# A change to a kernel

A Trainium2 kernel in Tile. Each change is traced through the code before it is run; then its result is given, and at the end why.

## The inputs

From the reference program:

~~~python
D_MODEL = 2048
BATCH = 1
SEQ = 512
DEPTH = 1
GDN_HEADS = 8
GDN_HEAD_DIM = 128
GDN_CONV = 4
GDN_CHUNK = 64
GDN_QK = GDN_HEADS * GDN_HEAD_DIM
GDN_V = GDN_HEADS * GDN_HEAD_DIM
GDN_CONV_CH = 2 * GDN_QK + GDN_V
MLA_HEADS = 8
QK_NOPE = 128
QK_ROPE = 64
V_HEAD = 128
Q_LORA = 512
KV_LORA = 512
ROPE_THETA = 10000.0
Q_BLOCK = 128
MAX_POS_OFFSET = 1024
MIX_WIDTH = GDN_V + MLA_HEADS * V_HEAD
D_FF = ((8 * D_MODEL + 3 * 256 - 1) // (3 * 256)) * 256
EPS = 1e-6
IN_WIDTH = GDN_CONV_CH + GDN_V + 2 * GDN_HEADS + Q_LORA + KV_LORA + QK_ROPE
IN_SPLITS = (
    GDN_CONV_CH,
    GDN_CONV_CH + GDN_V,
    GDN_CONV_CH + GDN_V + GDN_HEADS,
    GDN_CONV_CH + GDN_V + 2 * GDN_HEADS,
    GDN_CONV_CH + GDN_V + 2 * GDN_HEADS + Q_LORA,
    GDN_CONV_CH + GDN_V + 2 * GDN_HEADS + Q_LORA + KV_LORA,
)
kernel_name = "hymba_gdn_mla_swiglu_layer"
_drawn_inputs = setup_inputs
def setup_inputs(seed: int = 0) -> dict:
    key = jax.random.key(seed)
    ks = jax.random.split(key, 20)
    L = DEPTH
    f32 = jnp.float32
    def nrm(k, shape, fan_in):
        return jax.random.normal(k, shape, f32) * fan_in ** -0.5
    def gain(k, shape):
        return 1.0 + 0.02 * jax.random.normal(k, shape, f32)
    x = jax.random.normal(ks[0], (BATCH, SEQ, D_MODEL), f32)
    offsets = jax.random.randint(ks[1], (BATCH, 1), 0, MAX_POS_OFFSET, dtype=jnp.int32)
    positions = offsets + jnp.arange(SEQ, dtype=jnp.int32)[None, :]
    attn_norm_w = gain(ks[2], (L, D_MODEL))
    w_in = nrm(ks[3], (L, D_MODEL, IN_WIDTH), D_MODEL)
    conv_w = nrm(ks[4], (L, GDN_CONV, GDN_CONV_CH), GDN_CONV)
    a_log = jnp.log(jax.random.uniform(ks[5], (L, GDN_HEADS), f32, 1.0, 16.0))
    dt = jnp.exp(jax.random.uniform(ks[6], (L, GDN_HEADS), f32, math.log(1e-3), math.log(1e-1)))
    dt_bias = dt + jnp.log(-jnp.expm1(-dt))
    gdn_norm_w = gain(ks[7], (L, GDN_HEAD_DIM))
    q_norm_w = gain(ks[8], (L, Q_LORA))
    w_uq = nrm(ks[9], (L, Q_LORA, MLA_HEADS * (QK_NOPE + QK_ROPE)), Q_LORA)
    kv_norm_w = gain(ks[10], (L, KV_LORA))
    w_ukv = nrm(ks[11], (L, KV_LORA, MLA_HEADS * (QK_NOPE + V_HEAD)), KV_LORA)
    mla_out_norm_w = gain(ks[12], (L, V_HEAD))
    w_out = nrm(ks[13], (L, MIX_WIDTH, D_MODEL), MIX_WIDTH)
    ffn_norm_w = gain(ks[14], (L, D_MODEL))
    w_gate = nrm(ks[15], (L, D_MODEL, D_FF), D_MODEL)
    w_up = nrm(ks[16], (L, D_MODEL, D_FF), D_MODEL)
    w_down = nrm(ks[17], (L, D_FF, D_MODEL), D_FF)
    final_norm_w = gain(ks[18], (D_MODEL,))
    return {"x": x, "positions": positions, "attn_norm_w": attn_norm_w, "w_in": w_in,
            "conv_w": conv_w, "a_log": a_log, "dt_bias": dt_bias, "gdn_norm_w": gdn_norm_w,
            "q_norm_w": q_norm_w, "w_uq": w_uq, "kv_norm_w": kv_norm_w, "w_ukv": w_ukv,
            "mla_out_norm_w": mla_out_norm_w, "w_out": w_out, "ffn_norm_w": ffn_norm_w,
            "w_gate": w_gate, "w_up": w_up, "w_down": w_down, "final_norm_w": final_norm_w}
def setup_inputs(seed=0):
    import zlib
    import numpy as np
    out = dict(_drawn_inputs(seed))
    spreads = {}
    factors = {'gdn_norm_w': 7.977,
     'q_norm_w': 5.173,
     'kv_norm_w': 3.342,
     'mla_out_norm_w': 5.109,
     'ffn_norm_w': 4.606,
     'final_norm_w': 2.835}
    for name, (base, spread) in spreads.items():
        noise = np.random.default_rng([zlib.crc32(name.encode()), seed]).standard_normal(out[name].shape)
        drawn = base * np.exp(spread * noise) if base else spread * noise
        out[name] = __import__('jax').numpy.asarray(drawn.astype(out[name].dtype))
    for name, factor in factors.items():
        out[name] = (out[name] * factor).astype(out[name].dtype)
    return out
~~~

## The kernel

This version passes the check below. Parts that the changes do not touch are left out, as marked.

~~~python
import math
from contextlib import ExitStack
import numpy as np
import concourse.bass as bass
import concourse.tile as tile
from concourse import mybir
from concourse._compat import with_exitstack
F32 = mybir.dt.float32
F32R = mybir.dt.float32r
I32 = mybir.dt.int32
AF = mybir.ActivationFunctionType
ALU = mybir.AluOpType
AX = mybir.AxisListType
PSUM = bass.MemoryType.PSUM
P = 128
S = 512
D = 2048
NT = S // P
KD = D // P
NH = 8
DFF = 5632
NFF = DFF // P
EPS = 1e-6
ROPE_THETA = 10000.0
IN_W = 5200
# ... lines 26 to 29 left out
SCALE = 192.0 ** -0.5
ORDER = "0ppp0p1ppp01p1"
LAST = "0ppp0p1ppp01ppp1"
BASE = 16
NB = P // BASE
LEVELS = (16, 32, 64)
NEG = -1.0e30
HALF = P // 2
H = S // 2
C_UP, C_ONE, C_CAUS = (i * P for i in range(3))
C_LV = 3 * P
C_FREQ = C_LV + (len(LEVELS) - 1) * HALF
C_SGN = C_FREQ + 1
C_BLK = C_SGN + 1
C_ROW = C_BLK + NB
C_N = C_ROW + BASE
TWO_PI = 2.0 * math.pi
def _pieces():
    out, rest = [], TWO_PI
    for k in range(3):
        e = math.floor(math.log2(rest))
        q = 2.0 ** (e - 8)
        c = math.floor(rest / q) * q
        out.append(c)
        rest -= c
    out.append(float(np.float32(rest)))
    return out
PI_PARTS = _pieces()
# ... lines 58 to 75 left out
def layer_kernel(ctx: ExitStack, tc: tile.TileContext, x, positions, w_in, a_log, dt_bias, w_uq, w_ukv,
                 w_out, w_gate, w_up, w_down, final_norm_w, first, consts, out):
    nc = tc.nc
    const = ctx.enter_context(tc.tile_pool(name="const", bufs=1))
    wp = ctx.enter_context(tc.tile_pool(name="wp", bufs=3))
    ps = {}
    ps_stack = ctx.enter_context(ExitStack())
    def banks(**tags):
        ps_stack.close()
        ps.clear()
        for tag, n in tags.items():
            ps[tag] = ps_stack.enter_context(tc.tile_pool(name="ps_" + tag, bufs=n, space=PSUM, reuse_waits="tile"))
    def pbank(tag):
        return ps[tag].tile([P, S], F32, name=tag, tag=tag)
    def acc():
        return pbank("acc")
    def bank():
        return pbank("bank")
    banks(acc=4, bank=4)
    raws = {"pool": wp, "bufs": 2}
    def load_w(src, k, n, dst=None):
        raw = raws["pool"].tile([P, 1024], F32, name="raw", tag="raw", bufs=raws["bufs"])
        if dst is None:
            hi = wp.tile([P, 1024], F32R, name="whi", tag="whi")
            lo = wp.tile([P, 1024], F32R, name="wlo", tag="wlo")
        else:
            hi, lo = dst
        v = raw[:, :k * n].rearrange("p (k n) -> p k n", k=k)
        off = 0
        for part in (src if isinstance(src, list) else [src]):
            if len(part.shape) == 4:
                w = part.shape[2] * part.shape[3]
                v4 = v[:, :, off:off + w].rearrange("p k (a n) -> p k a n", a=part.shape[2])
                for j in range(k):
                    nc.sync.dma_start(v4[:, j], part[:, j])
            else:
                w = part.shape[2]
                nc.sync.dma_start(v[:, :, off:off + w], part)
            off += w
        nc.scalar.copy(hi[:, :k * n], raw[:, :k * n])
        nc.vector.tensor_tensor(out=lo[:, :k * n], in0=raw[:, :k * n],
                                in1=hi[:, :k * n].bitcast(F32), op=ALU.subtract)
        return (hi[:, :k * n].rearrange("p (k n) -> p k n", k=k),
                lo[:, :k * n].rearrange("p (k n) -> p k n", k=k))
    def mm3(ps, lh, ll, rh, rl, start, stop, further=False):
        nc.tensor.matmul(ps, lhsT=lh, rhs=rh, start=start, stop=False, skip_group_check=further)
        nc.tensor.matmul(ps, lhsT=lh, rhs=rl, start=False, stop=False, skip_group_check=further)
        nc.tensor.matmul(ps, lhsT=ll, rhs=rh, start=False, stop=stop, skip_group_check=further)
    def mm(ps, l, r, start=True, stop=True):
        nc.tensor.matmul(ps, lhsT=l, rhs=r, start=start, stop=stop)
    cst = const.tile([P, C_N], F32, name="cst")
    fst = const.tile([P, P], F32, name="fst")
    hn = const.tile([P, 4, NH], F32, name="hn")
    vec = const.tile([P, 2, P], F32, name="vec")
    rbc = const.tile([P, S], F32, name="rbc")
    nhalf = const.tile([P, 8], F32, name="nhalf")
# ... lines 132 to 135 left out
    def over_tiles(ap):
        return ap.rearrange("p (o c) -> p o c", o=1).broadcast_to([P, NT, ap.shape[1]])
    def rsq(out_ap, in_ap):
        nc.gpsimd.tensor_tensor(out=out_ap, in0=in_ap, in1=nhalf[:, :in_ap.shape[1]], op=ALU.pow)
# ... lines 140 to 142 left out
    w_out_v = w_out.rearrange("(k p) n -> p k n", p=P)
    wg_v = w_gate.rearrange("(k p) n -> p k n", p=P)
    wu_v = w_up.rearrange("(k p) n -> p k n", p=P)
    wd_v = w_down.rearrange("(k p) n -> p k n", p=P)
# ... lines 147 to 150 left out
    def pool(stack, name, bufs=1, side=None):
        return stack.enter_context(tc.tile_pool(name=name, bufs=bufs, side=side, reuse_waits="tile"))
    pool(right, "edge", side="right").tile([P, 32], F32, name="edge")
    hT_stack = right.enter_context(ExitStack())
    hpool = pool(hT_stack, "hT", side="right")
    hh = hpool.tile([P, KD, S], F32R, name="hh")
    hl = hpool.tile([P, KD, S], F32R, name="hl")
    xv = x.rearrange("(t p) d -> p t d", p=P)
    ssx = const.tile([P, NT, 20], F32, name="ssx")[:, :, 0:D // H]
    st4 = const.tile([P, 8], F32, name="st4")
    rstd = const.tile([P, NT], F32, name="rstd")
# ... lines 162 to 164 left out
    rows = xp.tile([P, 2, P], F32, name="rows", tag="rows", bufs=1)
# ... lines 166 to 170 left out
    xc = [xp.tile([P, NT, S], F32, name="xc", tag="xc") for _ in range(4)]
    for c in range(4):
        for o, n in ((0, 256), (256, 256)) if c == 0 else ((0, S),):
            nc.sync.dma_start(xc[c][:, :, o:o + n], xv[:, :, c * S + o:c * S + o + n])
        if c < 3:
            pre.append(load_w(w_in_v[:, 4 * c:4 * c + 4, 0:256], 4, 256))
    nc.sync.dma_start(cst, consts)
    vp = bank()
    nc.tensor.transpose(vp[:, P:P + 42], rows[0:42, 1, :], ident[0:42, 0:42])
    nc.vector.tensor_copy(vec[:, 1, 0:42], vp[:, P:P + 42])
    for k in range(KD):
# ... lines 182 to 187 left out
        nc.vector.scalar_tensor_tensor(out=hl[:, k, :], in0=tp, scalar=wk,
                                       in1=hh[:, k, :].bitcast(F32), op0=ALU.mult, op1=ALU.subtract)
    vp = bank()
    nc.tensor.transpose(vp[:, 0:96], rows[0:96, 0, :], ident[0:96, 0:96])
    nc.vector.tensor_copy(vec[:, 0, 0:96], vp[:, 0:96])
    for c in range(4):
        for t4 in range(NT):
            jx = xp.tile([P, S], F32, name="jx", tag="jx", bufs=1)
# ... lines 196 to 200 left out
    def rows_of(pl_, col, dst, tag, bufs=1, spare=0):
        dg = pl_.tile([P, S + spare], F32, name="dg", tag=tag, bufs=bufs)
        dg = dg[:, 0:S].rearrange("p (t c) -> p t c", t=NT)
        rp = bank()
        for t4 in range(NT):
            nc.vector.tensor_scalar(out=dg[:, t4, :], in0=ident, scalar1=col[:, t4:t4 + 1], scalar2=None,
                                    op0=ALU.mult)
            mm(rp[:, t4 * P:(t4 + 1) * P], ones, dg[:, t4, :])
        if dst is not None:
            nc.vector.tensor_copy(dst, rp)
        return rp
    rows_of(xp, rstd, rbc, "dg")
    rstd2 = const.tile([P, NT], F32, name="rstd2")
# ... lines 214 to 222 left out
    mixg = pool(mix_stack, "mixg").tile([P, NH, S], F32, name="mixg")
    mla_left = left.enter_context(ExitStack())
    cp = pool(mla_left, "cp")
    cqh = cp.tile([P, NT, S], F32R, name="cqh")
    cql = cp.tile([P, NT, S], F32R, name="cql")
    cosT = cp.tile([P, S], F32, name="cosT")
    sinT = cp.tile([P, S], F32, name="sinT")
    kr = [cp.tile([P, S], F32R, name=f"kr{f}") for f in range(2)]
    gd_stack = left.enter_context(ExitStack())
    gd = pool(gd_stack, "gd", bufs=2)
    dram = gd_stack.enter_context(tc.tile_pool(name="dram", bufs=2, space=bass.MemoryType.DRAM))
    def t4view(ap):
        return ap.rearrange("p (t c) -> p t c", t=NT)
    def split(dst_h, dst_l, src, w=None):
        if w is None:
            nc.scalar.copy(dst_h, src)
            nc.vector.tensor_tensor(out=dst_l, in0=src, in1=dst_h.bitcast(F32), op=ALU.subtract)
        else:
            nc.scalar.mul(dst_h, src, w)
            nc.vector.scalar_tensor_tensor(out=dst_l, in0=src, scalar=w, in1=dst_h.bitcast(F32),
                                           op0=ALU.mult, op1=ALU.subtract)
    def rotate(src, his, los, t1, t2):
        nc.vector.tensor_tensor(out=t1, in0=src, in1=cosT, op=ALU.mult)
        for b in range(4):
            o, i = slice(b * 32, b * 32 + 32), slice((b ^ 1) * 32, (b ^ 1) * 32 + 32)
            nc.vector.tensor_tensor(out=t2[o], in0=src[i], in1=sinT[i], op=ALU.mult)
        nc.gpsimd.tensor_tensor(out=t1, in0=t1, in1=t2, op=ALU.add)
        for f in range(2):
            split(his[f], los[f], t1[64 * f:64 * f + 64])
    def row(name, bufs=2):
        return gd.tile([P, S], F32, name="s_" + name, tag=name, bufs=bufs)
    ba = gd.tile([P, NT, 16], F32, name="ba", tag="ba", bufs=1)
    def narrow():
        a = acc()
        for kk in range(2):
            ks = slice(8 * kk, 8 * kk + 8)
            wh, wl = load_w([w_in_v[:, ks, KR0:KR0 + 64], w_in_v[:, ks, BA0:BA0 + 16]], 8, 80)
            for j in range(8):
                k = 8 * kk + j
                mm3(a[0:80, :], wh[:, j, :], wl[:, j, :], hh[:, k, :], hl[:, k, :], k == 0, k == KD - 1)
        n80 = row("es")
# ... lines 264 to 272 left out
    sc = gd.tile([P, 10, NT, NH], F32, name="sc", tag="sc", bufs=1)
    ea, tt_, ab, e_, z_, pl, beta, g_, gc, dec = (sc[:, i] for i in range(10))
    egc = gd.tile([P, NT, NH], F32, name="egc", tag="egc", bufs=1)
    egl = gd.tile([P, NT, NH], F32, name="egl", tag="egl", bufs=1)
    def perhead(row):
        return hn[:, row:row + 1, :].broadcast_to([P, NT, NH])
    gT = gd.tile([40, S], F32R, name="gT", tag="gT", bufs=1)
    sel = const.tile([40, NH], F32R, name="sel")
    def gates():
# ... lines 282 to 310 left out
        nc.scalar.activation(egl, glp, AF.Exp)
        nc.vector.tensor_tensor(out=dec, in0=glp, in1=gc, op=ALU.subtract)
        nc.scalar.activation(dec, dec, AF.Exp)
        tg = bank()
# ... lines 315 to 317 left out
        nc.scalar.copy(gT[0:8], tg[0:8, :])
        nc.vector.tensor_tensor(out=gT[32:40], in0=tg[0:8, :], in1=gT[0:8].bitcast(F32), op=ALU.subtract)
        nc.vector.tensor_copy(sel, ident[0:40, 0:8])
        nc.vector.tensor_copy(sel[32:40], ident[32:40, 32:40])
    def rotary_tables():
        pos = gd.tile([P, S], I32, name="pos", tag="kbe", bufs=1)
# ... lines 324 to 331 left out
        nc.vector.tensor_scalar(out=nq, in0=ang, scalar1=1.0 / TWO_PI, scalar2=m1, op0=ALU.mult, op1=ALU.add)
        nc.vector.tensor_scalar(out=nq, in0=nq, scalar1=m1, scalar2=None, op0=ALU.subtract)
        nc.vector.tensor_scalar(out=nq_h, in0=nq, scalar1=m2, scalar2=None, op0=ALU.add)
        nc.vector.tensor_scalar(out=nq_h, in0=nq_h, scalar1=m2, scalar2=None, op0=ALU.subtract)
        nc.vector.tensor_tensor(out=nq, in0=nq, in1=nq_h, op=ALU.subtract)
        for cpart in PI_PARTS:
            for part in (nq_h, nq):
# ... lines 339 to 346 left out
    def project(hp, pre=()):
        heads[hp] = [{"kq": gd.tile([P, 2, S], F32, name="kq", tag="kq")} for _ in range(2)]
        for part in range(4):
            accs = [acc() for _ in range(2)]
            c0 = part * 1024 + hp * 256
            for kk in range(4):
                if part == 0 and kk < len(pre):
                    wh, wl = pre[kk]
                else:
                    wh, wl = load_w(w_in_v[:, 4 * kk:4 * kk + 4, c0:c0 + 256], 4, 256)
                for f in range(2):
                    for j in range(4):
                        k = 4 * kk + j
                        fs = slice(f * P, (f + 1) * P)
                        mm3(accs[f], wh[:, j, fs], wl[:, j, fs], hh[:, k, :], hl[:, k, :], k == 0, k == KD - 1)
                if kk == 1:
                    yield
            for f in range(2):
                hd = heads[hp][f]
                if part == 3:
                    zt = gd.tile([P, S], F32, name="zt", tag="zt")
# ... lines 368 to 372 left out
                u = gd.tile([P, S + 4], F32, name="u", tag="u", bufs=1)
                y = gd.tile([P, S], F32, name="y", tag="y", bufs=1)
# ... lines 375 to 382 left out
                if part == 2:
                    vt = gd.tile([P, S], F32, name="vt", tag="vt", bufs=3)
                    nc.scalar.activation(vt, y, AF.Silu)
                    hd["v"] = vt
                else:
                    nc.scalar.activation(hd["kq"][:, 1 - part, :], y, AF.Silu)
            yield
    def delta(h):
        hd = heads[h // 2][h % 2]
        kT, qT, vT = hd["kq"][:, 0, :], hd["kq"][:, 1, :], hd["v"]
        def sq(name, bufs=2):
            return gd.tile([P, NT, P], F32, name=name, tag=name, bufs=bufs)
        def small(name, n=NT):
            return gd.tile([P, n], F32, name=name, tag=name)
        junk = gd.tile([P, P], F32, name="junk", tag="junk", bufs=1)
        def transposed(src):
            tp = bank()
            for t4 in range(NT):
                nc.tensor.transpose(tp[:, t4 * P:(t4 + 1) * P], src[:, t4 * P:(t4 + 1) * P], ident)
            return t4view(tp)
# ... lines 403 to 412 left out
        nc.vector.tensor_tensor(out=es, in0=t4view(gr), in1=gc[:, :, h:h + 1].broadcast_to([P, NT, P]),
                                op=ALU.subtract)
        nc.scalar.activation(es, es, AF.Abs)
        nc.scalar.activation(es, es, AF.Exp, scale=-1.0)
        qe = gd.tile([P, S], F32, name="qe", tag="qe", bufs=1)
        nc.scalar.activation(qe, gr, AF.Exp)
        for tp in range(2):
            kk = bank()
            kv = kk.rearrange("p (t a c) -> p t a c", t=2, a=2)
            for j in range(2):
                sl = slice((2 * tp + j) * P, (2 * tp + j + 1) * P)
# ... lines 424 to 430 left out
        T, R, Y = sq("T", 1), sq("R"), sq("Y", 1)
        blk = cst[:, C_BLK:C_BLK + NB].rearrange("p (o n q) -> p o n q", o=1, q=1)
        dd = gd.tile([P, NT, BASE], F32, name="dd", tag="dd", bufs=1)
        dr = dram.tile([P, NT * BASE], F32, name="dr", tag="dr")
        rep_ = gd.tile([P, BASE, NT, BASE], F32, name="rep", tag="rep", bufs=1)
        xs = gd.tile([P, BASE, NT], F32, name="xs", tag="xs", bufs=1)
        xt = gd.tile([P, BASE, NT], F32, name="xt", tag="xt", bufs=1)
# ... lines 438 to 446 left out
        for c in range(BASE - 1):
            n = BASE - 1 - c
            nc.vector.tensor_tensor(out=xt[:, c + 1:], in0=rep_[:, c + 1:, :, c],
                                    in1=xs[:, c:c + 1, :].broadcast_to([P, n, NT]), op=ALU.mult)
            nc.vector.tensor_tensor(out=xs[:, c + 1:], in0=xs[:, c + 1:], in1=xt[:, c + 1:], op=ALU.subtract)
        nc.vector.tensor_tensor(out=R.rearrange("p t (n c) -> p t n c", c=BASE),
                                in0=xs.rearrange("p r (t o) -> p t o r", o=1).broadcast_to([P, NT, NB, BASE]),
                                in1=blk.broadcast_to([P, NT, NB, BASE]), op=ALU.mult)
        def cols(ap):
            return ap.rearrange("p (t o) -> p t o", o=1).broadcast_to([P, NT, P])
# ... lines 457 to 471 left out
        for i, b in enumerate(LEVELS):
            k = HALF if b == HALF else P
            fp, zp = bank(), bank()
            for t4 in range(NT):
# ... lines 476 to 482 left out
            if k == HALF:
                nc.vector.tensor_copy(yh, zv)
            else:
                nc.vector.tensor_tensor(out=yh, in0=zv, op=ALU.mult,
                                        in1=over_tiles(cst[:, C_LV + i * HALF:C_LV + (i + 1) * HALF]))
# ... lines 488 to 490 left out
            flat = R[0:k].rearrange("p t c -> p (t c)").rearrange("p (n w b) -> p n w b", w=2, b=b)[:, :, 1, :]
            nc.vector.tensor_tensor(out=flat, in0=flat, op=ALU.subtract,
                                    in1=dp[0:k, 0:NT * HALF].rearrange("p (n b) -> p n b", b=b))
        wT = gd.tile([P, S], F32, name="wT", tag="vt", bufs=3)
# ... lines 495 to 500 left out
        for t4 in range(NT):
# ... lines 502 to 506 left out
            vn = gd.tile([P, P], F32, name="vn", tag="vn")
# ... lines 508 to 511 left out
            if t4 < NT - 1:
                mm(sp[:, P:2 * P], kdec[:, t4, :], vn)
                s_new = gd.tile([P, P], F32, name="st", tag="st")
                if st is None:
                    nc.vector.tensor_copy(s_new, sp[:, P:2 * P])
                else:
                    nc.vector.scalar_tensor_tensor(out=s_new, in0=st, scalar=egl[:, t4, h:h + 1],
                                                   in1=sp[:, P:2 * P], op0=ALU.mult, op1=ALU.add)
# ... lines 520 to 535 left out
        yield
    def latent(c0, accs):
        for pr in range(2):
            a2 = [acc() for _ in range(2)]
            for kk in range(4):
                cs = c0 + pr * 256
                wh, wl = load_w(w_in_v[:, 4 * kk:4 * kk + 4, cs:cs + 256], 4, 256)
                for f in range(2):
                    for j in range(4):
                        k = 4 * kk + j
                        fs = slice(f * P, (f + 1) * P)
                        mm3(a2[f], wh[:, j, fs], wl[:, j, fs], hh[:, k, :], hl[:, k, :], k == 0, k == KD - 1)
                if kk == 1:
                    yield
            accs += a2
            yield
    def normed(accs, w4, h_, l_, direct):
        lat = gd.tile([P, NT, S], F32, name="lat", tag="lat", bufs=1)
        lf = [lat[:, f, :] for f in range(NT)]
        ss = gd.tile([P, S], F32, name="ssl", tag="y", bufs=1)
        for f in range(NT):
# ... lines 557 to 562 left out
            else:
                s2 = gd.tile([P, S + 4], F32, name="s2l", tag="u", bufs=1)
# ... lines 565 to 569 left out
        col = gd.tile([P, 8], F32, name="col", tag="col")
# ... lines 571 to 576 left out
        for f in range(NT):
            src = accs[f] if direct else lf[f]
            nc.vector.scalar_tensor_tensor(out=lf[f], in0=src, scalar=w4[:, f:f + 1], in1=ss,
                                           op0=ALU.mult, op1=ALU.mult)
            split(h_[:, f, :], l_[:, f, :], lf[f])
    cq_ps, ckv_ps = [], []
    def dense():
        for hp in range(NH // 2):
            yield from project(hp, () if hp else pre)
        yield from latent(CQ0, cq_ps)
        normed(cq_ps, qw, cqh, cql, False)
        yield from latent(CKV0, ckv_ps)
# ... lines 589 to 595 left out
    for hp in range(NH // 2):
        d0, d1 = delta(2 * hp), delta(2 * hp + 1)
        for g in ORDER if hp < NH // 2 - 1 else LAST:
            next({"0": d0, "1": d1, "p": fill}[g], None)
    hT_stack.close()
    banks(op=1, score=3, acc=2, bank=2)
    big = pool(right, "big", side="right")
    x2h = [big.tile([P, NT, D // 2], F32, name=f"x2{h}", tag=f"b{h}") for h in range(2)]
    def x2s(t, k):
        h = k.start // (D // 2)
        return x2h[h][:, t, k.start - h * (D // 2):k.stop - h * (D // 2)]
    every = slice(0, NT)
    mix_right = right.enter_context(ExitStack())
    mgp = {"b": pool(mix_right, "mgb", side="right")}
    mla_right = right.enter_context(ExitStack())
    ckp = pool(mla_right, "ckv", side="right")
    ckh = ckp.tile([P, NT, S], F32R, name="ckh")
    ckl = ckp.tile([P, NT, S], F32R, name="ckl")
    for c in range(4):
        nc.scalar.dma_start(x2s(every, slice(c * S, (c + 1) * S)), xv[:, :, c * S:(c + 1) * S])
    def mix_group(slot):
        return tuple(mgp[slot].tile([P, 4, S], F32R, name=f"mg{n}", tag=f"mg{n}") for n in "hl")
    def gdn_group(g):
        mh, ml = mix_group("b")
        for h in range(4):
            split(mh[:, h, :], ml[:, h, :], mixg[:, 4 * g + h, :])
        return mh, ml
    def out_part(k0, mg, c, jo=None, between={}, n=S):
        ws = [load_w(w_out_v[:, k0 + 2 * kk:k0 + 2 * kk + 2, c * S:(c + 1) * S], 2, S) for kk in range(2)]
        for o in range(0, S, n):
            cs = slice(c * S + o, c * S + o + n)
            for t4 in range(NT):
                sl = slice(t4 * P, (t4 + 1) * P)
                a = acc()[:, 0:n]
                for k in range(4):
                    wh, wl = ws[k // 2]
                    mm3(a, mg[0][:, k, sl], mg[1][:, k, sl], wh[:, k % 2, o:o + n], wl[:, k % 2, o:o + n],
                        k == 0, k == 3)
                xs2 = x2s(t4, cs)
                nc.vector.tensor_tensor(out=xs2, in0=a, in1=xs2, op=ALU.add)
                if jo is not None:
                    nc.scalar.activation(jo[:, 0:n], xs2, AF.Square, accum_out=ssx[:, t4, cs.start // H:cs.start // H + 1])
                if (o, t4) in between:
                    between[o, t4]()
    mg_g = gdn_group(0)
    normed(ckv_ps, kvw, ckh, ckl, True)
    gd_stack.close()
    mgp["a"] = pool(mla_right, "mga", side="right")
    mp_ = pool(mla_left, "mla", bufs=2)
    out_part(0, mg_g, 0)
    def proj_lat(src, part, n_out):
        wh, wl = load_w(src, NT, 128 * n_out)
        res = []
        for f in range(n_out):
            a = acc()
            fs = slice(f * P, (f + 1) * P)
            for k in range(NT):
                mm3(a, wh[:, k, fs], wl[:, k, fs], part[0][:, k, :], part[1][:, k, :], k == 0, k == NT - 1)
            res.append(a)
        return res
    def q_pair(hp):
        hs = slice(2 * hp, 2 * hp + 2)
        qn = []
        for a in proj_lat(w_uq_v[:, :, hs, 0:128], (cqh, cql), 2):
            th = mp_.tile([P, S], F32R, name="qnh", tag="qnh")
            tl = mp_.tile([P, S], F32R, name="qnl", tag="qnl")
            split(th, tl, a)
            qn.append((th, tl))
        (a,) = proj_lat(w_uq_v[:, :, hs, 128:192], (cqh, cql), 1)
        qr = [mp_.tile([P, S], F32R, name="qr", tag="qr") for _ in range(2)]
        rotate(a, [qr[0][0:64], qr[1][64:128]], [qr[0][64:128], qr[1][0:64]],
               mp_.tile([P, S], F32, name="t1", tag="t1", bufs=1), mp_.tile([P, S], F32, name="t2", tag="t2", bufs=1))
        return qn, qr
    def k_pair(hp):
        kn = []
        for a in proj_lat(w_ukv_v[:, :, 2 * hp:2 * hp + 2, 0:128], (ckh, ckl), 2):
            th = mp_.tile([P, S], F32R, name="knh", tag="knh")
            tl = mp_.tile([P, S], F32R, name="knl", tag="knl")
            split(th, tl, a)
            kn.append((th, tl))
        return kn
    def v_pair(hp):
        wh, wl = load_w(w_ukv_v[:, :, 2 * hp:2 * hp + 2, 128:256], NT, 256)
        v = mp_.tile([P, NT, 256], F32, name="v", tag="v")
        for tp in range(2):
            a = acc()
            for j in range(2):
                t4 = 2 * tp + j
                sl = slice(t4 * P, (t4 + 1) * P)
                for k in range(NT):
                    mm3(a[:, j * 256:(j + 1) * 256], ckh[:, k, sl], ckl[:, k, sl], wh[:, k, :], wl[:, k, :],
                        k == 0, k == NT - 1)
            nc.scalar.copy(v[:, 2 * tp:2 * tp + 2, :].rearrange("p t c -> p (t c)"), a)
        return v
    def attend(h, qn, qr, kn, v, mg):
        rows = slice(64 * (h % 2), 64 * (h % 2) + 64)
        same, other = kr[h % 2], kr[1 - h % 2]
        nm, ssum, sso, f = (mp_.tile([P, NT], F32, name=n, tag=n) for n in ("nmx", "ssum", "sso", "fo"))
        op = pbank("op")
        for i in range(NT):
            n = max((i + 1) * P, 256)
            qs = slice(i * P, (i + 1) * P)
            sp = pbank("score")
            seq = [(qn[0][:, qs], kn[0][:, :n]), (qn[0][:, qs], kn[1][:, :n]), (qn[1][:, qs], kn[0][:, :n]),
                   (qr[:, qs], same[:, :n]), (qr[rows, qs], other[rows, :n])]
            for j, (l, r) in enumerate(seq):
                mm(sp[:, :n], l, r, j == 0, j == len(seq) - 1)
            n = (i + 1) * P
            nc.vector.tensor_tensor(out=sp[:, qs], in0=sp[:, qs], in1=causal, op=ALU.add)
            nc.vector.tensor_reduce(out=nm[:, i:i + 1], in_=sp[:, :n], op=ALU.max, axis=AX.X)
            nc.vector.tensor_scalar(out=nm[:, i:i + 1], in0=nm[:, i:i + 1], scalar1=-SCALE, scalar2=None, op0=ALU.mult)
            pr = mp_.tile([P, S], F32, name="pr", tag="pr")
            nc.scalar.activation(pr[:, :n], sp[:, :n], AF.Exp, bias=nm[:, i:i + 1], scale=SCALE,
                                 accum_out=ssum[:, i:i + 1])
            pp = bank()
            for j in range(i + 1):
                nc.tensor.transpose(pp[:, j * P:(j + 1) * P], pr[:, j * P:(j + 1) * P], ident)
            pt = mp_.tile([P, S], F32, name="pt", tag="pt")
            nc.vector.tensor_copy(pt[:, :n], pp[:, :n])
            for j in range(i + 1):
                mm(op[:, qs], pt[:, j * P:(j + 1) * P], v[:, j, (h % 2) * P:(h % 2 + 1) * P], j == 0, j == i)
        junk = mp_.tile([P, P], F32, name="junk2", tag="junk2", bufs=1)
        for t4 in range(NT):
            nc.scalar.activation(junk, op[:, t4 * P:(t4 + 1) * P], AF.Square, accum_out=sso[:, t4:t4 + 1])
        nc.vector.tensor_tensor(out=ssum, in0=ssum, in1=ssum, op=ALU.mult)
        nc.vector.tensor_scalar(out=ssum, in0=ssum, scalar1=EPS, scalar2=None, op0=ALU.mult)
        nc.vector.scalar_tensor_tensor(out=sso, in0=sso, scalar=1.0 / P, in1=ssum, op0=ALU.mult, op1=ALU.add)
        rsq(f, sso)
        on = mp_.tile([P, NT, P], F32, name="on", tag="on", bufs=1)
        for t4 in range(NT):
            nc.vector.tensor_scalar(out=on[:, t4, :], in0=op[:, t4 * P:(t4 + 1) * P], scalar1=f[:, t4:t4 + 1],
                                    scalar2=None, op0=ALU.mult)
        yield
        tp = bank()
        for t4 in range(NT):
            nc.tensor.transpose(tp[:, t4 * P:(t4 + 1) * P], on[:, t4, :], ident)
        split(mg[0][:, h % 4, :], mg[1][:, h % 4, :], tp, mw)
        yield
    mg_a = mix_group("a")
    for hp in range(NH // 2):
        qp, kn, v = q_pair(hp), k_pair(hp), v_pair(hp)
        if hp == 2:
            mg_b = mix_group("b")
        a0, a1 = (attend(2 * hp + f, qp[0][f], qp[1][f], kn[f], v, mg_a if hp < 2 else mg_b) for f in range(2))
        if hp < 2:
            if hp:
                mg_g = gdn_group(hp)
            parts = [(4 * hp, mg_g, c) for c in range(hp == 0, 4)]
        else:
            parts = [(8, mg_a, c) for c in range(2 * hp - 4, 2 * hp - 2)]
        next(a0)
        next(a1)
        out_part(*parts[0])
        next(a0)
        next(a1)
        for args in parts[1:]:
            out_part(*args)
    mla_left.close()
    mix_stack.close()
    mla_right.close()
    banks(acc=2, x=2, y=1, z=1, bank=2)
    N7 = 7
    dram2 = ctx.enter_context(tc.tile_pool(name="dram2", bufs=1, space=bass.MemoryType.DRAM))
    x2d = [dram2.tile([P, NT * S], F32, name=f"x2d{c}", tag=f"x2d{c}") for c in range(4)]
    NG = NFF // 4
    actd = [dram2.tile([P, 4 * S], F32, name=f"actd{g}", tag=f"actd{g}") for g in range(NG)]
    cb_stack = left.enter_context(ExitStack())
    cb = pool(cb_stack, "cb")
    ch = cb.tile([P, N7, KD // 2, H], F32R, name="ch")
    cl = cb.tile([P, N7, KD // 2, H], F32R, name="cl")
    tr_stack = left.enter_context(ExitStack())
    tr = pool(tr_stack, "tr")
    jo = pbank("y")
    def operands(i):
        at, bt = (tr.tile([P, 2, H], F32, name=n, tag=n, bufs=m) for n, m in (("sa", 2), ("sb", 1)))
        tt = tr.tile([P, 3, H], F32, name="sc3", tag="sc3", bufs=1)
        for k, dst in ((2 * i, at), (2 * i + 1, bt)):
            tp = bank()
            for t4 in range(NT):
                nc.tensor.transpose(tp[:, t4 * P:(t4 + 1) * P], x2s(t4, slice(k * P, (k + 1) * P)), ident)
            nc.scalar.mul(dst.rearrange("p a n -> p (a n)"), tp, fw[:, k:k + 1])
        nc.vector.tensor_tensor(out=tt[:, 0, :], in0=at[:, 1, :], in1=at[:, 0, :], op=ALU.subtract)
        nc.vector.tensor_tensor(out=tt[:, 1, :], in0=bt[:, 1, :], in1=tt[:, 0, :], op=ALU.subtract)
        nc.gpsimd.tensor_tensor(out=at[:, 1, :], in0=bt[:, 1, :], in1=at[:, 1, :], op=ALU.subtract)
        nc.gpsimd.tensor_tensor(out=tt[:, 2, :], in0=bt[:, 0, :], in1=tt[:, 1, :], op=ALU.subtract)
        for o, n, src in ((2, 2, bt), (0, 2, at), (4, 3, tt)):
            split(ch[:, o:o + n, i, :], cl[:, o:o + n, i, :], src)
    steps = [{}, {(0, 1): lambda: operands(0), (0, 3): lambda: operands(1)},
             {(0, 1): lambda: operands(2), (0, 3): lambda: operands(3)},
             {(0, 1): lambda: operands(4), (0, 3): lambda: operands(5), (H, 2): lambda: operands(6)}]
    nc.vector.memset(ssx, 0.0)
    for c in range(4):
        out_part(12, mg_b, c, jo, steps[c], H if c == 3 else S)
        nc.scalar.dma_start(x2d[c].rearrange("p (t n) -> p t n", t=NT),
                            x2s(every, slice(c * S, (c + 1) * S)))
    operands(7)
    nc.vector.tensor_reduce(out=st4[:, 0:4], in_=ssx, op=ALU.add, axis=AX.X)
    nc.vector.tensor_scalar(out=st4[:, 0:4], in0=st4[:, 0:4], scalar1=1.0 / D, scalar2=EPS,
                            op0=ALU.mult, op1=ALU.add)
    rsq(rstd, st4[:, 0:4])
    mix_right.close()
    tr_stack.close()
    gu_right = right.enter_context(ExitStack())
    gu = pool(gu_right, "gu", side="right")
    def unit(w_v, c0, dst, buf, ahead=lambda: None, first_sum="raw"):
        raw = big.tile([P, KD, 2 * P], F32, name="wraw", tag=buf)
        for kk in range(4):
            nc.sync.dma_start(raw[:, 4 * kk:4 * kk + 4, :], w_v[:, 4 * kk:4 * kk + 4, c0:c0 + 2 * P])
        rv = raw.rearrange("p (i k) (f n) -> p i k f n", k=2, f=2)
        a11, a12, a21, a22 = (rv[:, :, k, f, :] for f in range(2) for k in range(2))
        def half(tag):
            return pbank(tag)[:, 0:H]
        def sum_of(x, y, op, tag="raw"):
            t = (wp.tile([P, 1024], F32, name="raw", tag="raw", bufs=2) if tag == "raw"
                 else gu.tile([P, 1024], F32, name="sw", tag=tag))
            t = t.rearrange("p (i n) -> p i n", n=P)
            nc.vector.tensor_tensor(out=t, in0=x, in1=y, op=op)
            return t
        def product(ps_, w, m, start=False):
            hi = wp.tile([P, 1024], F32R, name="whi", tag="whi").rearrange("p (i n) -> p i n", n=P)
            lo = wp.tile([P, 1024], F32R, name="wlo", tag="wlo").rearrange("p (i n) -> p i n", n=P)
            split(hi, lo, w)
            for i in range(KD // 2):
                mm3(ps_, hi[:, i, :], lo[:, i, :], ch[:, m, i, :], cl[:, m, i, :],
                    start and i == 0, i == KD // 2 - 1, not start)
        def kept(ps_, name):
            t = gu.tile([P, H], F32, name=name, tag=name, bufs=2)
            nc.scalar.copy(t, ps_)
            return t
        def added(f, t, ps_, other):
            nc.vector.tensor_tensor(out=dst[:, f, t * H:(t + 1) * H], in0=ps_, in1=other, op=ALU.add)
        X, Z, Y = half("x"), half("z"), half("y")
        product(X, a11, 0, True)
        p1 = kept(X, "p1")
        s1 = sum_of(a21, a22, ALU.add, first_sum)
        s2 = sum_of(s1, a11, ALU.subtract, "sw")
        product(Z, a12, 2, True)
        added(0, 0, Z, p1)
        product(X, s2, 5)
        u2 = kept(X, "u2")
        product(Y, s1, 4, True)
        p5 = kept(Y, "p5")
        product(X, sum_of(a11, a21, ALU.subtract), 1)
        added(1, 1, X, p5)
        product(Y, sum_of(a12, s2, ALU.subtract), 3)
        added(0, 1, Y, u2)
        ahead()
        product(X, a22, 6)
        nc.scalar.copy(dst[:, 1, 0:H], X)
        ahead()
    def act_group(g):
        a = big.tile([P, 2, 4, S], F32R, name="ag", tag=f"b{g % 2}")
        ah, al = a[:, 0], a[:, 1]
        v = actd[g].rearrange("p (k n) -> p k n", n=S)
        for o in (0, 2):
            dst = tuple(t_[:, o:o + 2, :].rearrange("p k n -> p (k n)") for t_ in (ah, al))
            load_w(v[:, o:o + 2, :], 2, S, dst)
        return ah, al
    def down_w(g, c, kk):
        return load_w(wd_v[:, 4 * g + 2 * kk:4 * g + 2 * kk + 2, c * S:(c + 1) * S], 2, S)
    ws0 = []
    for u in range(NFF // 2):
        g, o = divmod(u, 2)
        s = gu.tile([P, 2, S], F32, name="sg", tag="sg", bufs=2)
        def gated():
            nc.vector.tensor_tensor(out=s, in0=s, op=ALU.mult,
                                    in1=rbc.rearrange("p (o n) -> p o n", o=1).broadcast_to([P, 2, S]))
            nc.scalar.activation(s, s, AF.Silu)
        unit(wg_v, u * 2 * P, s, "b0", first_sum="raw" if u else "up")
        if u:
            gated()
        t = gu.tile([P, 2, S], F32, name="up", tag="up")
        if u == NFF // 2 - 1:
            cur = act_group(0)
            unit(wu_v, u * 2 * P, t, "b1", lambda: ws0.append(down_w(0, 0, len(ws0))))
        else:
            unit(wu_v, u * 2 * P, t, "b1")
        if u == 0:
            rows_of(gu, rstd, rbc, "dg")
            gated()
        nc.vector.tensor_tensor(out=s, in0=t, in1=s, op=ALU.mult)
        nc.scalar.dma_start(actd[g].rearrange("p (k n) -> p k n", n=S)[:, 2 * o:2 * o + 2, :], s)
    banks(bank=8)
    gu_right.close()
    cb_stack.close()
    ap_ = pool(left, "act", bufs=2)
    x2 = ap_.tile([P, NT, D], F32, name="x2b", tag="x2b", bufs=1)
    fin = ap_.tile([P, D], F32, name="fin", bufs=1)
    fh = ap_.tile([P, KD, S], F32R, name="fh", tag="fh", bufs=1)
    fl = ap_.tile([P, KD, S], F32R, name="fl", tag="fl", bufs=1)
    raws.update(pool=ap_, bufs=4)
    def x2_part(c):
        nc.sync.dma_start(x2[:, :, c * S:(c + 1) * S], x2d[c].rearrange("p (t n) -> p t n", t=NT))
    ws_last = []
    def last_w(c, kk):
        ks = slice(4 * c + 2 * kk, 4 * c + 2 * kk + 2)
        dst = tuple(t[:, ks, :].rearrange("p k n -> p (k n)") for t in (fh, fl))
        ws_last.append(load_w(wd_v[:, 4 * NG - 4 + 2 * kk:4 * NG - 2 + 2 * kk, c * S:(c + 1) * S], 2, S, dst))
    def down(g, ah, al):
        nxt = None
        for c in range(4):
            if c == 2:
                nxt = act_group(g + 1)
            cs = slice(c * S, (c + 1) * S)
            ws = ws0 if g == c == 0 else [down_w(g, c, kk) for kk in range(2)]
            if g == 0:
                x2_part(c)
            if g >= NG - 3:
                last_w(2 * (g - NG + 3) + c // 2, c % 2)
            for t4 in range(NT):
                sl = slice(t4 * P, (t4 + 1) * P)
                a = bank()
                for k in range(4):
                    wh, wl = ws[k // 2]
                    mm3(a, ah[:, k, sl], al[:, k, sl], wh[:, k % 2, :], wl[:, k % 2, :], k == 0, k == 3)
                nc.vector.scalar_tensor_tensor(out=x2[:, t4, cs], in0=a, scalar=rstd[:, t4:t4 + 1],
                                               in1=x2[:, t4, cs], op0=ALU.mult, op1=ALU.add)
        return nxt
    for g in range(NG - 1):
        if g == NG - 2:
            nc.sync.dma_start(fin, final_norm_w.rearrange("(o d) -> o d", o=1).broadcast_to([P, D]))
        cur = down(g, *cur)
    prev = cur
    out_v = out.rearrange("(t p) d -> p t d", p=P)
    ws = ws_last
    ah, al = prev
    for t4 in range(NT):
        sl = slice(t4 * P, (t4 + 1) * P)
        s1 = ap_.tile([P, 2], F32, name="s1f", tag="s1f")
        ys = []
        for c in range(4):
            cs = slice(c * S, (c + 1) * S)
            a = bank()
            for k in range(4):
                wh, wl = ws[2 * c + k // 2]
                mm3(a, ah[:, k, sl], al[:, k, sl], wh[:, k % 2, :], wl[:, k % 2, :], k == 0, k == 3)
            nc.vector.scalar_tensor_tensor(out=x2[:, t4, cs], in0=a, scalar=rstd[:, t4:t4 + 1],
                                           in1=x2[:, t4, cs], op0=ALU.mult, op1=ALU.add)
            jf = ap_.tile([P, S], F32, name="jf", tag="jf", bufs=1)
            nc.scalar.activation(jf, x2[:, t4, cs], AF.Square, accum_out=ssx[:, t4, c:c + 1])
            y = ap_.tile([P, S], F32, name="yf", tag="sg", bufs=4)
            nc.vector.tensor_tensor(out=y, in0=x2[:, t4, cs], in1=fin[:, cs], op=ALU.mult)
            ys.append(y)
        nc.vector.tensor_reduce(out=s1[:, 0:1], in_=ssx[:, t4, 0:4], op=ALU.add, axis=AX.X)
        nc.vector.tensor_scalar(out=s1[:, 0:1], in0=s1[:, 0:1], scalar1=1.0 / D, scalar2=EPS,
                                op0=ALU.mult, op1=ALU.add)
        rsq(s1[:, 1:2], s1[:, 0:1])
        for c in range(4):
            if c % 2:
                nc.scalar.mul(ys[c], ys[c], s1[:, 1:2])
            else:
                nc.vector.tensor_scalar(out=ys[c], in0=ys[c], scalar1=s1[:, 1:2], scalar2=None, op0=ALU.mult)
            nc.sync.dma_start(out_v[:, t4, c * S:(c + 1) * S], ys[c])
_INS = ["x", "positions", "w_in", "a_log", "dt_bias", "w_uq", "w_ukv", "w_out", "w_gate", "w_up", "w_down"]
_NORMS = ["attn_norm_w", "ffn_norm_w", "q_norm_w", "kv_norm_w", "gdn_norm_w", "mla_out_norm_w"]
def _first(inputs):
    f = np.zeros((P, 3, P), np.float32)
    f[:, 0, :] = np.eye(P)
    f[0:96, 1, :] = np.asarray(inputs["conv_w"])[0].reshape(96, P)
    f[0:42, 2, :] = np.concatenate([np.asarray(inputs[n])[0].reshape(-1, P) for n in _NORMS])
    return f
def kernel(**inputs):
    import concourse.bacc as bacc
    from concourse.bass_utils import run_bass_kernel_spmd
    nc = bacc.Bacc("TRN2", target_bir_lowering=False, num_devices=1)
    arrays = {f"in_{n}": np.ascontiguousarray(inputs[n])[0] for n in _INS}
    arrays["in_positions"] = arrays["in_positions"][None]
    arrays["in_final_norm_w"] = np.ascontiguousarray(inputs["final_norm_w"])
    arrays["in_first"] = _first(inputs)
    arrays["in_consts"] = _constants()
    args = [nc.dram_tensor(n, a.shape, mybir.dt.from_np(a.dtype), kind="ExternalInput").ap()
            for n, a in arrays.items()]
    args.append(nc.dram_tensor("out_0", (S, D), F32, kind="ExternalOutput").ap())
    with tile.TileContext(nc) as tc:
        layer_kernel(tc, *args)
    r = run_bass_kernel_spmd(nc, [arrays], core_ids=[0])
    return r.results[0]["out_0"].reshape(1, S, D)
~~~

## The check

Each version is built for the chip and then run in the instruction-level simulator with its race detector on. The run must end, and the outputs must be finite and agree with the reference within bounds. A version can fail by a data race, a semaphore race, a deadlock, NaN or inf, wrong values, a read of memory that it has not written, or a refusal by the build. The simulator fills memory that was never written with NaN and refuses most reads of bytes that still belong to an earlier tile. Tile gives a tile its slot at its first write; tiles of one tag take their slots in the order in which the code first writes them, while other ready work may be reordered; a deadlock over slots is found when the kernel is built.

## Change 1, to the kernel above

~~~diff
--- before.py
+++ after.py
@@ -797,7 +797,7 @@
     tr_stack.close()
     gu_right = right.enter_context(ExitStack())
     gu = pool(gu_right, "gu", side="right")
-    def unit(w_v, c0, dst, buf, ahead=lambda: None, first_sum="raw"):
+    def unit(w_v, c0, dst, buf, ahead=lambda: None, first_sum="raw", third_sum="raw"):
         raw = big.tile([P, KD, 2 * P], F32, name="wraw", tag=buf)
         for kk in range(4):
             nc.sync.dma_start(raw[:, 4 * kk:4 * kk + 4, :], w_v[:, 4 * kk:4 * kk + 4, c0:c0 + 2 * P])
@@ -807,7 +807,7 @@
             return pbank(tag)[:, 0:H]
         def sum_of(x, y, op, tag="raw"):
             t = (wp.tile([P, 1024], F32, name="raw", tag="raw", bufs=2) if tag == "raw"
-                 else gu.tile([P, 1024], F32, name="sw", tag=tag))
+                 else gu.tile([P, 1024], F32, name="sw", tag=tag, bufs=2 if tag == "sg" else None))
             t = t.rearrange("p (i n) -> p i n", n=P)
             nc.vector.tensor_tensor(out=t, in0=x, in1=y, op=op)
             return t
@@ -835,7 +835,7 @@
         u2 = kept(X, "u2")
         product(Y, s1, 4, True)
         p5 = kept(Y, "p5")
-        product(X, sum_of(a11, a21, ALU.subtract), 1)
+        product(X, sum_of(a11, a21, ALU.subtract, third_sum), 1)
         added(1, 1, X, p5)
         product(Y, sum_of(a12, s2, ALU.subtract), 3)
         added(0, 1, Y, u2)
@@ -861,7 +861,7 @@
             nc.vector.tensor_tensor(out=s, in0=s, op=ALU.mult,
                                     in1=rbc.rearrange("p (o n) -> p o n", o=1).broadcast_to([P, 2, S]))
             nc.scalar.activation(s, s, AF.Silu)
-        unit(wg_v, u * 2 * P, s, "b0", first_sum="raw" if u else "up")
+        unit(wg_v, u * 2 * P, s, "b0", **({} if u else {"first_sum": "up", "third_sum": "sg"}))
         if u:
             gated()
         t = gu.tile([P, 2, S], F32, name="up", tag="up")
@@ -891,14 +891,17 @@
         ks = slice(4 * c + 2 * kk, 4 * c + 2 * kk + 2)
         dst = tuple(t[:, ks, :].rearrange("p k n -> p (k n)") for t in (fh, fl))
         ws_last.append(load_w(wd_v[:, 4 * NG - 4 + 2 * kk:4 * NG - 2 + 2 * kk, c * S:(c + 1) * S], 2, S, dst))
+    ws0 = [ws0]
     def down(g, ah, al):
         nxt = None
         for c in range(4):
             if c == 2:
                 nxt = act_group(g + 1)
             cs = slice(c * S, (c + 1) * S)
-            ws = ws0 if g == c == 0 else [down_w(g, c, kk) for kk in range(2)]
+            ws = ws0.pop(0) if ws0 else [down_w(g, c, kk) for kk in range(2)]
             if g == 0:
+                if c < 3:
+                    ws0.append([down_w(0, c + 1, kk) for kk in range(2)])
                 x2_part(c)
             if g >= NG - 3:
                 last_w(2 * (g - NG + 3) + c // 2, c % 2)
~~~

### Trace

1. The diff in order, no judgement.
- `unit` gains `third_sum="raw"`.
- In `sum_of`, the non-raw branch passes `bufs=2 if tag == "sg" else None` to `gu.tile([P, 1024], F32, ...)`.
- The a11-a21 sum gets its tag from `third_sum`.
- For u=0 the gate unit passes `first_sum="up"` and `third_sum="sg"`; for other u it passes nothing.
- `ws0 = [ws0]` is placed before `down`. `down` pops a pair if `ws0` is non-empty, and for g=0, c<3 it loads the pair for c+1 before the matmuls of c. This touches tags whi and wlo (wp, 3 slots), raw (ap_, 4 slots) and the sync queue.

2. Sizes and tag consistency. `s = gu.tile([P, 2, S], F32, name="sg", tag="sg", bufs=2)` takes 2*512*4 = 4096 bytes per partition. The new tile takes 1024*4 = 4096 bytes. Both name two slots, so gu does not grow. Tags "up" and "sw" get `None` where no argument stood before. Another tile in gu, `name="up", tag="up"`, omits it and takes the pool's one slot. That `None` means the same as omission is likely, but the signature is not printed; a small doubt stays.

3. Does the third sum destroy `s`, which `unit` is filling? In u=0 the first write to `s` is `added(0, 0, Z, p1)`, into `dst[:, 0, 0:256]`. It precedes the sum call in the code, so `s` has sg slot 0 and the sum has slot 1. The sum's only readers are the `split` in `product(X, ..., 1)`: a ScalarE copy and a VectorE subtract. Then it is released. The partial `s` stays untouched in the other slot.

4. Next trips on sg. The `s` of u=1 is first written at its own `added(0, 0, ...)`, after the u=0 sum's reads, and takes slot 1. The `s` of u=2 takes slot 0 after the store of u=0 by `nc.scalar.dma_start(actd[g]...)`. That store depends on `gated()`, `rows_of` and the up unit of u=0, none of which needs the `s` of u=2. The last trip, u=21, alternates likewise. No wait points backwards.

5. Could the sum's wait for its slot hold up `added(0,0)`? The sum must follow the first write of `s`, which needs Z from product 2 and `p1` from product 0. Neither reads the third sum. `added(0,0)` comes first on VectorE as well. This closes.

6. Tag up at u=0: `s1` occupies the single slot and is read by the s2 subtraction and by `product(Y, s1, 4, True)`. `t` is first written in the later `wu_v` unit, after those reads. The keyword dictionary gives the same `first_sum` as before: "up" at u=0, "raw" by default otherwise.

7. Operands of the new sum: `a11` and `a21` are strided SBUF views of `wraw`, all `[P, 8, 128]`; the output is F32 in SBUF on VectorE. Both inputs start at partition 0. The bytes of sg slot 1 lie in the right-hand region after `mix_right.close()`. `reuse_waits="tile"` on gu makes the first write wait for the earlier owners, whose readers are all emitted before it.

8. The names in `ws0`. The lambda `ws0.append(down_w(0, 0, len(ws0)))` runs twice inside the up unit of u=21, with len 0 and then 1, before the rebinding. So the list holds (0,0,0) and (0,0,1), and the wrapper is `[[W0, W1]]`. `down` only calls pop and append, so it creates no local name.

9. The loop by hand for g=0.
- c=0: pop W0,W1; append W2,W3 from `down_w(0, 1, kk)`.
- c=1: pop W2,W3; append W4,W5 for column 2.
- c=2: pop W4,W5; append W6,W7 for column 3.
- c=3: pop W6,W7; nothing is appended.

At g=1 the list is empty and the old branch loads column c itself. The middle trip g=5 and the last call g=9 do the same. The final loop uses `ws_last`. Every column meets its own weights.

10. Is it a deadlock to have four pairs outstanding over three whi/wlo slots? W0, W1, W2 fill the slots. The hi copy of W3 waits for the release of W0, after the fourth t4 of c=0. Those matmuls read W0, W1, `ah` and `al` and write four banks out of `banks(bank=8)`. They read nothing of W3. Even if ScalarE stands at the W3 copy and VectorE behind it at the subtract, TensorE can finish c=0 with no evacuation, since it needs only four of eight banks.

11. c=1 under the same strict order. W4 waits for W1, released by c=0. W5 waits for W2, released by the matmuls of c=1. These need W2, W3 and banks 5 to 8. W3 has been split once W0 went, and the banks are free. VectorE evacuates c=0 before the subtract of W5 in code order. This is no cycle.

12. c=2 and c=3. `act_group(1)` writes tag b1 after the wraw of the last up unit, which is finished. W6 waits for W3 (c=1) and W7 for W4 (c=2). The matmuls of c=2 need W4, W5 and the four banks evacuated from c=0; those of c=3 need the ones from c=1. For g=1, W8 waits for W5 and W9 for W6, both released by g=0. The chain always points to earlier columns.

13. Raw slots and the sync queue. W2 and W3 take ap_ slots 1 and 2, W4 and W5 take 3 and 4. The two loads of `act_group(1)` wait for the splits of W2 and W3; W6 and W7 wait for those of W4 and W5. W5's split waits only for the matmuls of c=1. `x2_part(0)` and `x2_part(1)` stand ahead of these waiting loads, so the evacuations that free banks for c=2 and c=3 have their data. `x2_part(2)` stands behind W6 and W7, but its evacuation frees banks needed only at g=1. This closes too.

14. Data under the matmuls. The first ap_ loads overlay `ch`/`cl` or gaps, and `ap_` comes from `pool(...)` with `reuse_waits="tile"`. The weights come from the input `w_down`, written by nobody in the kernel. `actd[1]` is written by stores ordered by Tile's dependencies. The PSUM flags are unchanged: each `a` starts with k == 0 and stops at k == 3.

15. Weighing. The riskiest access is the first write of W3, whose slot is freed only by matmuls written after it. `banks(bank=8)` and the fact that those matmuls read only W0 and W1 close it. The second is the sum in sg, closed by the two slots and by `added(0, 0, Z, p1)` coming first. The remaining doubts are `bufs=None` and the builder's handling of the deferred slot. The forecast is that the version passes.

Verdict before the run: it passes the check (chance of passing: 90 in 100).

### Result

The version passed the check. It also gave the right result on a Trainium2 chip.

## Why change 1 passed

A near version read memory that it had not written, or went out of bounds:

~~~text
RuntimeError: Attempt to read data for sbuf tensor x2b_18057 (id: 2009) accessed memory that's potentially conflicting with
  - ch_7545 (line 764, id: 937)
~~~

From that version to this one:

~~~diff
--- before.py
+++ after.py
@@ -892,4 +892,5 @@
         dst = tuple(t[:, ks, :].rearrange("p k n -> p (k n)") for t in (fh, fl))
         ws_last.append(load_w(wd_v[:, 4 * NG - 4 + 2 * kk:4 * NG - 2 + 2 * kk, c * S:(c + 1) * S], 2, S, dst))
+    ws0 = [ws0]
     def down(g, ah, al):
         nxt = None
@@ -898,8 +899,8 @@
                 nxt = act_group(g + 1)
             cs = slice(c * S, (c + 1) * S)
-            ws = ws0 if g == c == 0 else [down_w(g, c, kk) for kk in range(2)]
-            if g == 0 and c:
-                x2_part(c - 1)
-            if g == 0 and c == 3:
+            ws = ws0.pop(0) if ws0 else [down_w(g, c, kk) for kk in range(2)]
+            if g == 0:
+                if c < 3:
+                    ws0.append([down_w(0, c + 1, kk) for kk in range(2)])
                 x2_part(c)
             if g >= NG - 3:
~~~

The easiest place to break was the read of `x2` in the `down` accumulation, which takes `in1=x2[:, t4, cs]` and writes the same bytes. For g=0 those bytes must first come from `x2_part(c)`.

In this version `if g == 0:` calls `x2_part(c)` on every trip before the `t4` loop, so columns 0 to 3 are each loaded before their first read. The new prefetch stands just ahead of it and changes only the weights.

The near version called `x2_part(c - 1)` only when `c` was nonzero, plus `x2_part(c)` at c=3. At c=0 nothing had loaded column 0, yet the accumulation read it. The message names a read of `x2b` conflicting with `ch`, the tile whose pool `cb_stack.close()` had released. The instruction is not named; the c=0 accumulation is the likely reader. Columns 1 and 2 were also loaded one trip late. The rule, from the code and message: a tile's columns need a writer before the first read by VectorE.

The weights also hold. `W3` waits for `W0`, which the c=0 matmuls release while reading only `W0` and `W1`. They fill four of the eight banks. The third sum has the second `sg` slot, and both its readers follow it at once. The version also gave the right result on the chip.

The trace in hindsight. Steps 9 to 13 decided it: the pairing of weights with columns, the three `whi`/`wlo` slots, the eight banks and the four raw slots all recount correctly. Steps 3 to 5 close the borrowed `sg` slot. 

The gap is `x2`. Step 13 places `x2_part(0)` and `x2_part(1)` in the sync queue only to exclude a deadlock, and step 14 checks `ch`, weights and `actd` without asking who writes each column of `x2` before its read. That is where the near version failed.

The pass settles step 2's doubt over `bufs=None` for the build, and step 15's doubt over the deferred slot. Step 2 was a guess about an unprinted signature.

To carry over. When a prefetch is moved around in a loop whose body accumulates into a loaded tile, check on the first trip that the load of that trip's own columns is written before the accumulation reads them, besides checking slots and queues.
